# A change to a kernel

A Trainium2 kernel in raw Bass. Each change is traced through the code before it is run; then its result is given, and at the end why.

## The inputs

From the reference program:

~~~python
D_MODEL = 1024
BATCH = 1
SEQ = 2048
DEPTH = 2
DEC_BATCH = 8
DEC_SEQ = 16
PAST_LEN = 128
CHUNK = 64
N_PAST_CHUNKS = 8
PAST_BAND = N_PAST_CHUNKS * CHUNK
BAND = (N_PAST_CHUNKS + 1) * CHUNK
MIX_WIDTH = 3 * D_MODEL // 4
X_WIDTH = D_MODEL // 4
D_INNER = MIX_WIDTH + X_WIDTH
HD_A = 64
H_A = MIX_WIDTH // HD_A
REL_CLIP = 128
DK_B = 128
DV_B = 128
H_B = MIX_WIDTH // DK_B
H_X = 4
HD_X = X_WIDTH // H_X
N_MEM = 256
N_MIXERS = 2
N_A = (DEPTH + 1) // 2
N_B = DEPTH // 2
D_PROJ = 3 * MIX_WIDTH + X_WIDTH + D_INNER
EPS = 1e-6
NEG = -1e30
F32 = jnp.float32
kernel_name = 'hybrid_streaming_encoder_step'
_drawn_inputs = setup_inputs
def setup_inputs(seed: int = 0) -> dict:
    key = jax.random.key(seed)
    ks = jax.random.split(key, 18)
    band_len = min(PAST_BAND, PAST_LEN)
    def nrm(k, shape, s=1.0):
        return s * jax.random.normal(k, shape, F32)
    return {
        'x_prompt': nrm(ks[0], (BATCH, SEQ, D_MODEL)),
        'x_sample': nrm(ks[1], (DEC_BATCH, DEC_SEQ, D_MODEL)),
        'cache_a_k': nrm(ks[2], (N_A, DEC_BATCH, band_len, H_A, HD_A)),
        'cache_a_v': nrm(ks[3], (N_A, DEC_BATCH, band_len, H_A, HD_A)),
        'state_b': nrm(ks[4], (N_B, DEC_BATCH, H_B, DK_B, DV_B), 0.3),
        'cache_mem_k': nrm(ks[5], (DEPTH, DEC_BATCH, N_MEM, H_X, HD_X)),
        'cache_mem_v': nrm(ks[6], (DEPTH, DEC_BATCH, N_MEM, H_X, HD_X)),
        'mem_prompt': nrm(ks[7], (BATCH, N_MEM, D_MODEL)),
        'ln_g': 1.0 + nrm(ks[8], (DEPTH, D_MODEL), 0.02),
        'w_in': nrm(ks[9], (DEPTH, D_MODEL, D_PROJ), D_MODEL ** -0.5),
        'w_out': nrm(ks[10], (DEPTH, D_INNER, D_MODEL), D_INNER ** -0.5),
        'rel_bias_table': nrm(ks[11], (N_A, H_A, 2 * REL_CLIP + 1), 0.5),
        'lower_bounds': nrm(ks[12], (N_B, MIX_WIDTH)),
        'hgrn_norm_g': 1.0 + nrm(ks[13], (N_B, MIX_WIDTH), 0.02),
        'mem_norm_g': 1.0 + nrm(ks[14], (DEPTH, D_MODEL), 0.02),
        'w_mem_kv': nrm(ks[15], (DEPTH, D_MODEL, 2 * X_WIDTH), D_MODEL ** -0.5),
        'final_g': 1.0 + nrm(ks[16], (D_MODEL,), 0.02),
    }
def setup_inputs(seed=0):
    import zlib
    import numpy as np
    out = dict(_drawn_inputs(seed))
    spreads = {}
    factors = {'hgrn_norm_g': 6.024, 'mem_norm_g': 2.773, 'final_g': 2.858}
    for name, (base, spread) in spreads.items():
        noise = np.random.default_rng([zlib.crc32(name.encode()), seed]).standard_normal(out[name].shape)
        drawn = base * np.exp(spread * noise) if base else spread * noise
        out[name] = __import__('jax').numpy.asarray(drawn.astype(out[name].dtype))
    for name, factor in factors.items():
        out[name] = (out[name] * factor).astype(out[name].dtype)
    return out
~~~

## The kernel

This version passes the check below. Parts that the changes do not touch are left out, as marked.

~~~python
from contextlib import ExitStack
import concourse.bass as bass
from concourse import mybir
F32 = mybir.dt.float32
F32R = mybir.dt.float32r
U32 = mybir.dt.uint32
ALU = mybir.AluOpType
ACT = mybir.ActivationFunctionType
AX_X = mybir.AxisListType.X
P = 128
D = 1024
KD = D // P
SEQ = 2048
NT = SEQ // P
TS = NT
NTOK = SEQ + P
SB, SL = 8, 16
MIX = 768
MG = MIX // P
HA, HD = 12, 64
HX = 4
NMEM = 256
XW = HX * HD
NG = (3 * MIX + XW + D) // P
CHUNK = 64
BAND = 640
# ... lines 27 to 29 left out
BIG = 1e30
GQ, GK, GV, GX, GG = 0, MG, 2 * MG, 3 * MG, 3 * MG + 2
BLOCKS = [(0, 512), (512, 512), (1024, 384), (1408, 384), (1792, 384)]
NBLK = len(BLOCKS)
def wait(eng, sem, value):
    if not (isinstance(value, int) and value <= 0):
        eng.wait_ge(sem, value)
# ... lines 37 to 50 left out
        self.nc, self.held, self.ctx, self._software = nc, [], ExitStack(), software
# ... lines 52 to 56 left out
    def software(self, name):
        return self._software.enter_context(self.nc.semaphore(name))
# ... lines 59 to 62 left out
                def _(pool):
                    for s in self.held:
                        pool.sem_clear(s)
# ... lines 66 to 68 left out
        self.sem, self.loads = sem(name), []
    def issue(self, sp):
        for out, src in self.loads:
            sp.dma_start(out, src).then_inc(self.sem, 16)
    def wait(self, eng):
        eng.wait_ge(self.sem, 16 * len(self.loads))
class Chain:
    def __init__(self, eng, sem):
        self.eng, self.sem, self.n = eng, sem, 0
# ... lines 78 to 81 left out
def hybrid_encoder(nc, x_prompt, x_sample, cache_a_k, cache_a_v, state_b, cache_mem_k, cache_mem_v, mem_prompt,
# ... lines 83 to 86 left out
    with top, nc.allow_non_contiguous_dma(reason="channel vectors onto partitions, and the small bias table"):
        def dram(name, shape):
            return nc.dram_tensor(name, shape, F32, kind="Internal").ap()
        def sb_in(ctx):
            return lambda name, shape, dt=F32: ctx.enter_context(nc.sbuf_tensor(name, shape, dt))
        def sb_far_in(ctx):
            return lambda name, shape, dt=F32: ctx.enter_context(nc.sbuf_tensor(name, shape, dt, side="right"))
        def ps_in(ctx):
            return lambda name, shape, dt=F32: ctx.enter_context(nc.psum_tensor(name, shape, dt))
        software = top.enter_context(ExitStack())
        sb = sb_in(top)
        proj = dram("proj", (NG, P, NTOK))
        kgate = dram("kgate", (MG, P, NTOK))
        x_mid = dram("x_mid", (NT + 1, P, D))
        ext = dram("ext", (HA, P, 768))
        ident = sb("ident", [P, P])
# ... lines 103 to 109 left out
        mem_kT = sb("mem_kT", [P, 2, 2, NMEM])
        mem_v = sb("mem_v", [P, 2, 2, XW])
# ... lines 112 to 132 left out
    ident, g_ln, g_mem, g_hgrn, lb, lb1 = (v[n] for n in ("ident", "g_ln", "g_mem", "g_hgrn", "lb", "lb1"))
    neg_half, seqmask, mem_kT, mem_v, ext = (v[n] for n in ("neg_half", "seqmask", "mem_kT", "mem_v", "ext"))
    mem_k_prompt, mem_v_prompt = v["mem_k_prompt"], v["mem_v_prompt"]
    s_cols, s_tab, s_mem, s_ext, s_out = (sem(f"su_{n}") for n in ("cols", "tab", "mem", "ext", "out"))
# ... lines 137 to 139 left out
    s_sq, s_ms, s_rs, s_xn, s_tp, s_ev, s_wg, s_kv, s_kvev, s_kt, s_ktev, s_lbx, s_lbe = (
        sem(f"su_{n}") for n in ("sq", "ms", "rs", "xn", "tp", "ev", "wg", "kv", "kvev", "kt", "ktev", "lbx", "lbe"))
    with ExitStack() as ctx:
        sb, ps = sb_in(ctx), ps_in(ctx)
# ... lines 144 to 149 left out
        rs = sb("rs", [P, 2])
# ... lines 151 to 158 left out
        TP = [ps(f"suTP{i}", [P, 512]) for i in range(4)]
# ... lines 160 to 279 left out
    s_sq, s_ms, s_rs, s_xn, s_tp, s_hi, s_lo = (sem(f"nt{l}_{n}") for n in ("sq", "ms", "rs", "xn", "tp", "hi", "lo"))
    with ExitStack() as ctx:
        sb, ps = sb_in(ctx), ps_in(ctx)
        xt = [sb(f"nt{l}_x{i}", [P, D]) for i in range(4)]
# ... lines 284 to 287 left out
        rs = sb(f"nt{l}_rs", [P, 4])
        TP = [[ps(f"nt{l}_tp{i}{h}", [P, 512]) for h in range(2)] for i in range(2)]
# ... lines 290 to 297 left out
            def _(sp):
                def body(t, p):
                    wait(sp, s_xn, t - 3)
                    sp.dma_start(xt[p][:], x_of(t)).then_inc(s_in[p], 16)
                tiles(sp, body)
                ahead.issue(sp)
# ... lines 304 to 321 left out
            def _(pool):
                def body(t, p):
                    pool.wait_ge(s_ms, t + 1)
                    wait(pool, s_xn, t - 3)
                    nc.gpsimd.tensor_tensor(rs[:, p:p + 1], ms[:, p:p + 1], neg_half[:, 0:1], ALU.pow).then_inc(s_rs, 1)
                tiles(pool, body)
# ... lines 328 to 353 left out
            def _(pe):
                def body(t, p):
                    pe.wait_ge(s_xn, t + 1)
                    wait(pe, s_lo, t * 2 - 2)
                    for k in range(KD):
                        ins = nc.tensor.transpose(TP[p % 2][k // 4][:, (k % 4) * P:(k % 4 + 1) * P],
                                                  xn[p % 2][:, k * P:(k + 1) * P], ident[:])
                        if k % 4 == 3:
                            ins.then_inc(s_tp, 1)
                tiles(pe, body)
# ... lines 364 to 369 left out
    plain, gate, forget = "plain", "gate", "forget"
# ... lines 371 to 376 left out
        sb, ps = sb_in(ctx), ps_in(ctx)
# ... lines 378 to 386 left out
            def _(pool):
                def body(i, _):
                    wait(pool, s_wg, i * 2)
                    pool.dma_start(wraw[:], w_pairs[i]).then_inc(s_w, 16)
                sweep(pool, 1, NG // 2, 1, body)
# ... lines 392 to 407 left out
                def high(c, p):
                    act.wait_ge(s_wg, c + 1)
                    wait(act, s_mm, (c - 1) * NBLK)
                    nc.scalar.copy(wh[p][:], wg[:]).then_inc(s_wh, 1)
# ... lines 412 to 436 left out
                def low(c, p):
                    wait(dve, s_w, (c - p) * 8)
                    wait(dve, s_wl, c)
                    nc.vector.tensor_tensor(wg[:], wraw[:, :, p * P:(p + 1) * P],
                                            g_ln[:, l].unsqueeze(2).to_broadcast([P, KD, P]), ALU.mult).then_inc(s_wg, 1)
                    dve.wait_ge(s_wh, c + 1)
                    nc.vector.tensor_tensor(wl[p][:], wg[:], wh[p][:].bitcast(F32), ALU.subtract).then_inc(s_wl, 1)
# ... lines 444 to 485 left out
    s_tp, s_ev = sem("ko_tp"), sem("ko_ev")
    jobs = [(g, t) for t in range(NT - 4, NT + 1) for g in (GK, GV)]
    with ExitStack() as ctx:
        sb, ps = sb_in(ctx), ps_in(ctx)
        src = [sb(f"ko_src{i}", [P, MG, P]) for i in range(2)]
        dst = [sb(f"ko_dst{i}", [P, MIX]) for i in range(2)]
        TP = [[ps(f"ko_tp{i}{h}", [P, 512]) for h in range(2)] for i in range(2)]
        with nc.Block() as block:
            @block.sync
            def _(sp):
                for n, (g, t) in enumerate(jobs):
                    wait(sp, s_tp, n - 1)
                    sp.dma_start(src[n % 2][:], proj[g:g + MG, :, t * P:(t + 1) * P].rearrange("g p n -> p g n")
                                 ).then_inc(s_in[n % 2], 16)
                    if n == len(jobs) - 4:
                        ahead.issue(sp)
            @block.gpsimd
            def _(pool):
                for n, (g, t) in enumerate(jobs):
                    pool.wait_ge(s_ev, 2 * n + 2)
                    if t == TS:
                        out = (a_k_sample if g == GK else a_v_sample)[0].rearrange("b s h d -> (b s) (h d)")
                    else:
                        r = (t - (NT - 4)) * P
                        out = (a_k_prompt if g == GK else a_v_prompt)[0, 0, r:r + P].rearrange("p h d -> p (h d)")
                    pool.dma_start(out, dst[n % 2][:]).then_inc(s_out[n % 2], 16)
                for i in range(2):
                    pool.wait_ge(s_out[i], 16 * (len(jobs) // 2))
            @block.tensor
            def _(pe):
                for n in range(len(jobs)):
                    pe.wait_ge(s_in[n % 2], 16 * (n // 2 + 1))
                    wait(pe, s_ev, 2 * n - 2)
                    for g in range(MG):
                        ins = nc.tensor.transpose(TP[n % 2][g // 3][:, (g % 3) * P:(g % 3 + 1) * P], src[n % 2][:, g], ident[:])
                    ins.then_inc(s_tp, 1)
            @block.vector
            def _(dve):
                for n in range(len(jobs)):
                    dve.wait_ge(s_tp, n + 1)
                    wait(dve, s_out[n % 2], 16 * (n // 2))
                    for h in range(2):
                        nc.vector.tensor_copy(dst[n % 2][:, h * 384:(h + 1) * 384], TP[n % 2][h][:, 0:384]).then_inc(s_ev, 1)
class Unit:
    def __init__(self, col, tiles, split, score, bias, pv, heads=(0,), at=None):
        self.col, self.tiles, self.split, self.score, self.bias, self.pv = col, tiles, split, score, bias, pv
        self.width = tiles * P
        self.heads = heads
        self.at = at
# ... lines 535 to 537 left out
    for cols, rows, q, k in unit.score:
        ins = nc.tensor.matmul(sc[rows, cols], q, k, start=True, stop=True)
# ... lines 540 to 546 left out
    src = sc if unit.bias is None else se
    w = unit.width // len(unit.heads)
    for i, h in enumerate(unit.heads):
        ins = nc.scalar.activation(se[:, i * w:(i + 1) * w], src[:, i * w:(i + 1) * w], ACT.Exp, bias=minimum[:, i:i + 1],
                                   scale=-1.0, accum_out=total[:, h:h + 1])
# ... lines 552 to 554 left out
        at = tp_cols(unit, i)
        ins = nc.tensor.transpose(tp[:, at:at + P], se[:, i * P:(i + 1) * P], ident[:])
# ... lines 557 to 576 left out
    for n, (rows, i, cols, val) in enumerate(unit.pv):
        col = unit.col + head(i) * HD
        ins = nc.tensor.matmul(ob[rows, col:col + HD], pt[:, i * P + cols.start:i * P + cols.stop], val,
                               start=first[sum_of(rows, i)] == n, stop=last[sum_of(rows, i)] == n)
# ... lines 581 to 586 left out
        g, po = h // 2, HD * (h % 2)
# ... lines 588 to 592 left out
def sample_attention(nc, name, sem, sb_in, ps_in, ident, units_of, loads, o_s, bias_width, ahead, extra=None, later=None,
                     side=None):
    s_ld, s_tp, s_eva, s_evd, s_sc, s_min, s_exp, s_pv, s_rs, s_bias = (
        sem(f"{name}_{n}") for n in ("ld", "tp", "eva", "evd", "sc", "min", "exp", "pv", "rs", "bias"))
    with ExitStack() as ctx:
        sb, ps = sb_in(ctx), ps_in(ctx)
        bufs, dmas, turns = loads(sb)
        se = [sb(f"{name}_se{i}", [P, bias_width]) for i in range(2)]
        pt = [sb(f"{name}_pt{i}", [P, bias_width]) for i in range(2)]
        mn = sb(f"{name}_mn", [P, 16])
        tot = sb(f"{name}_tot", [P, 16])
        rs = sb(f"{name}_rs", [P, 16])
        SC = [ps(f"{name}_SC{i}", [P, 1024]) for i in range(2)]
        TP = ps(f"{name}_TP", [P, 1024])
        OB = ps(f"{name}_OB", [P, 1024])
        units = units_of(bufs)
        U, NR = len(units), len(turns)
# ... lines 610 to 612 left out
            def _(sp):
                for out, src in dmas:
                    sp.dma_start(out, src).then_inc(s_ld, 16)
                if later:
                    later.issue(sp)
                if side:
                    side.sync(sp)
            @block.gpsimd
            def _(pool):
                if side:
                    side.gpsimd(pool)
# ... lines 624 to 633 left out
                def scores(u):
                    wait(pe, s_exp, u - 1)
                    unit_scores(nc, units[u], SC[u % 2]).then_inc(s_sc, 1)
                def values(u):
                    pe.wait_ge(s_eva, NR + u + 1)
                    pe.wait_ge(s_evd, NR + u + 1)
                    unit_pv(nc, units[u], pt[u % 2], OB).then_inc(s_pv, 1)
# ... lines 641 to 657 left out
                def low_min(u):
                    dve.wait_ge(s_sc, u + 1)
                    unit_min(nc, units[u], SC[u % 2], se[u % 2], mn[:, u:u + 1]).then_inc(s_min, 1)
# ... lines 661 to 689 left out
                def exp(u):
                    act.wait_ge(s_min, u + 1)
                    unit_exp(nc, units[u], SC[u % 2], se[u % 2], mn[:, u:u + 1], tot[:, u:u + 1]).then_inc(s_exp, 1)
# ... lines 693 to 706 left out
    score, pv = [], []
    n = tiles - (1 if new is not None else 0)
    for half in range(2):
        rows = slice(64 * half, 64 * half + 64)
        for at in range(0, n * P, 512):
# ... lines 712 to 714 left out
    for half in range(2):
        rows = slice(64 * half, 64 * half + 64)
# ... lines 717 to 729 left out
        rows = slice(b * SL, (b + 1) * SL)
# ... lines 731 to 734 left out
def sample_band(nc, sem, sb_in, ps_in, v, o_s, ahead, later):
    ident, proj, seqmask = v["ident"], v["proj"], v["seqmask"]
# ... lines 737 to 739 left out
    def loads(sb):
# ... lines 741 to 744 left out
        bias = sb("sa_bias", [P, HA, 5 * P])
# ... lines 746 to 752 left out
    def units_of(bufs):
        kT, vals, knew, vnew, q, tb, tn, bias, off, offn = bufs
        return [halves(h, HD * (h % 2), h // 2, q, kT, knew, vals, vnew, 5, 3, bias[:, h], h * HD) for h in range(HA)]
    def extra(bufs, dve, s_bias):
        kT, vals, knew, vnew, q, tb, tn, bias, off, offn = bufs
# ... lines 758 to 775 left out
def sample_cross(nc, l, sem, sb_in, ps_in, v, o_s, ahead, side):
    ident, proj, seqmask = v["ident"], v["proj"], v["seqmask"]
    raw, vals = ahead.raw, ahead.vals
    name = f"sx{l}"
    def loads(sb):
# ... lines 781 to 783 left out
        bias = sb(f"{name}_bias", [P, 4, 2 * P])
# ... lines 785 to 789 left out
    def units_of(bufs):
        kT, vals, q, off, bias = bufs
        flat = bias[:].rearrange("p b n -> p (b n)")
        return [halves(h, HD * (h % 2), h // 2, q, kT, None, vals, None, 8, 4, flat, MIX + h * HD) for h in range(HX)]
    def extra(bufs, dve, s_bias):
        kT, vals, q, off, bias = bufs
# ... lines 796 to 800 left out
def sample_hgrn(nc, sem, sb_in, ps_in, v, o_s, later):
    ident, proj, seqmask, neg_half = v["ident"], v["proj"], v["seqmask"], v["neg_half"]
    tok = slice(SEQ, NTOK)
    LEVELS = 5
    s_ld, s_st, s_tp, s_ev, s_lv, s_cp, s_qz, s_o, s_kz, s_kv, s_s, s_oc, s_sq, s_ms, s_rs, s_out, c_pool, c_dve = (
        sem(f"sh_{n}") for n in ("ld", "st", "tp", "ev", "lv", "cp", "qz", "o", "kz", "kv", "s", "oc", "sq", "ms", "rs",
                                 "out", "cpool", "cdve"))
    with ExitStack() as ctx:
        sb, ps = sb_in(ctx), ps_in(ctx)
# ... lines 810 to 820 left out
        ssq, ms, rs = (sb(f"sh_{n}", [P, MG]) for n in ("ssq", "ms", "rs"))
        SC = [ps(f"sh_SC{i}", [P, 1024]) for i in range(2)]
        TP = ps("sh_TP", [P, 1024])
        OB = ps("sh_OB", [P, 1024])
        with nc.Block() as block:
# ... lines 826 to 869 left out
            def _(act):
                act.wait_ge(s_oc, 1)
                nc.scalar.activation(sq[:], o_s[:, 0:MIX], ACT.Square).then_inc(s_sq, 1)
            @block.vector
            def _(dve):
# ... lines 875 to 878 left out
                for m in (1, 2, 4, 8):
# ... lines 880 to 882 left out
                    tot = two(tm[m], 1)
# ... lines 884 to 890 left out
                dve.wait_ge(s_tp, 1)
                nc.vector.tensor_copy(inat[:].rearrange("p (c n) -> p c n", n=384),
                                      TP[:].rearrange("p (c n) -> p c n", n=512)[:, :, 0:384]).then_inc(s_ev, 1)
                for i in range(LEVELS):
                    dve.wait_ge(s_lv, i + 1)
                    nc.vector.copy_predicated(am[:].rearrange("p (c n) -> p c n", n=P),
                                              masks[:, i:i + 1].bitcast(U32).to_broadcast([P, MG, P]),
                                              SC[i % 2][:, 0:MIX].rearrange("p (h n) -> p h n", n=P)).then_inc(s_cp, 1)
                    dve.wait_ge(s_cp, i + 1)
                dve.wait_ge(s_tp, 2)
                nc.vector.tensor_copy(knat[:].rearrange("p (c n) -> p c n", n=384),
                                      TP[:].rearrange("p (c n) -> p c n", n=512)[:, :, 0:384]).then_inc(s_ev, 1)
                dve.wait_ge(s_ev, 2)
                dve.wait_ge(s_st, 16 * MG)
                for h in range(MG):
# ... lines 906 to 910 left out
                    nc.vector.tensor_tensor(kz[h % 2][:], knat[:, hs].unsqueeze(1).to_broadcast([P, SB, P]),
                                            seqmask[:].unsqueeze(2).to_broadcast([P, SB, P]), ALU.mult).then_inc(s_kz, 1)
# ... lines 913 to 916 left out
                nc.vector.tensor_copy(o_s[:, 512:MIX], OB[:, 512:MIX]).then_inc(s_oc, 1)
                dve.wait_ge(s_sq, 1)
                link(nc.vector.tensor_reduce(ssq[:], sq[:].rearrange("p (h d) -> p h d", d=P), AX_X, ALU.add))
                nc.vector.tensor_scalar(ms[:], ssq[:], 1.0 / P, EPS, ALU.mult, ALU.add).then_inc(s_ms, 1)
                dve.wait_ge(s_rs, 1)
# ... lines 922 to 925 left out
            def _(pe):
                def turn(src):
                    for g in range(MG):
                        at = (g % 3) * P + 512 * (g // 3)
                        ins = nc.tensor.transpose(TP[:, at:at + P], src[:, g * P:(g + 1) * P], ident[:])
                    ins.then_inc(s_tp, 1)
# ... lines 932 to 958 left out
class SplitOutWeights:
    BUFS = 4
    def __init__(self, nc, l, sem, sb, v, woh, wol, bias):
        self.nc, self.l, self.v, self.woh, self.wol, self.bias = nc, l, v, woh, wol, bias
        self.s_in = [sem(f"wo{l}_in{i}") for i in range(self.BUFS)]
        self.s_h, self.s_l, self.s_b = sem(f"wo{l}_h"), sem(f"wo{l}_l"), sem(f"wo{l}_b")
        self.raw = [sb(f"wo{l}_raw{i}", [P, D]) for i in range(self.BUFS)]
    def sync(self, sp):
        for k in range(KD):
            wait(sp, self.s_l, k - self.BUFS + 1)
            sp.dma_start(self.raw[k % self.BUFS][:], self.v["w_out"][self.l, k * P:(k + 1) * P]
                         ).then_inc(self.s_in[k % self.BUFS], 16)
            if k == self.BUFS - 1 and self.bias is not None:
                sp.dma_start(self.bias[:], bass.AP(self.v["ext"].tensor, P - 1, [[767, P], [P * 768, HA], [1, BAND]])
                             ).then_inc(self.s_b, 16)
    def gpsimd(self, pool):
        if self.bias is not None:
            pool.wait_ge(self.s_b, 16)
    def rows(self, u):
        for k in range(KD // HX * u, KD // HX * (u + 1)):
            yield k, self.v["g_hgrn"][:, k:k + 1] if self.l == 1 and k < MG else 1.0
    def scalar(self, act, u):
        for k, g in self.rows(u):
            act.wait_ge(self.s_in[k % self.BUFS], 16 * (k // self.BUFS + 1))
            self.nc.scalar.activation(self.woh[:, k], self.raw[k % self.BUFS][:], ACT.Copy, scale=g).then_inc(self.s_h, 1)
    def vector(self, dve, u):
        for k, g in self.rows(u):
            dve.wait_ge(self.s_h, k + 1)
            self.nc.vector.scalar_tensor_tensor(out=self.wol[:, k], in0=self.raw[k % self.BUFS][:], scalar=g,
                                                in1=self.woh[:, k].bitcast(F32), op0=ALU.mult, op1=ALU.subtract
                                                ).then_inc(self.s_l, 1)
def mix(nc, l, software, sb_in, ps_in, v):
    with ExitStack() as ctx:
        sb = sb_in(ctx)
        o_s = sb(f"o_s{l}", [P, D])
        woh = wol = bias = None
        with ExitStack() as outer:
            sem_l = outer.enter_context(Semaphores(nc, software))
            cross = cross_loads(l, sem_l, v["sb_far_in"](outer), v)
            with ExitStack() as inner:
                if l == 0:
                    band = band_loads(sem_l, sb_in(inner), v)
                    keys_out(nc, sem_l, sb_in, ps_in, v["ident"], v["proj"], v["a_k_prompt"], v["a_v_prompt"],
                             v["a_k_sample"], v["a_v_sample"], band)
                    sample_band(nc, sem_l, sb_in, ps_in, v, o_s, band, cross)
                else:
                    sample_hgrn(nc, sem_l, sb_in, ps_in, v, o_s, cross)
            woh = sb(f"woh{l}", [P, KD, D], F32R)
            wol = sb(f"wol{l}", [P, KD, D], F32R)
            bias = sb("pr_bias", [P, HA, BAND]) if l == 0 else None
# ... lines 1009 to 1015 stand in the diff
    nm = f"pr{l}_"
    U = (HA if band else 0) + 1
    PRE, MID = 1, (0 if band else 1)
    PER_D, PER_A = PRE + 1 + MID + U, PRE + MID + U
    LEVELS = 8
    both = ["tp", "eva", "evd", "sc", "min", "exp", "pv", "rs", "o", "yg", "yh", "yl", "op", "xadd", "ldg"]
    of_layer = (["vc", "kc", "bias"] if band else
                ["out", "ldf", "fsq", "fms", "frs", "fsc", "hst", "hcp", "hv", "ocp", "lv", "cp", "kv", "s", "osq", "oms", "ors", "init"])
    S = {n: sem(nm + n) for n in both + of_layer}
    s_ld = [sem(nm + f"ld{i}") for i in range(2)]
    s_ldk = [sem(nm + f"ldk{i}") for i in range(2 if band else 0)]
    s_ldx = [sem(nm + f"ldx{i}") for i in range(2)]
    s_stx = [sem.software(nm + f"stx{i}") for i in range(2)]
    LOADS = 3 if band else 5
    with ExitStack() as ctx:
        sb, ps = sb_in(ctx), ps_in(ctx)
        xq = [sb(nm + f"xq{i}", [P, 2, P]) for i in range(2)]
        gt = sb(nm + "gate", [P, KD, P])
        xt = [sb(nm + f"x{i}", [P, D]) for i in range(2)]
        se = [sb(nm + f"se{i}", [P, HX * NMEM]) for i in range(min(U, 2))]
        pt = [sb(nm + f"pt{i}", [P, BAND if band else HX * NMEM]) for i in range(min(U, 2))]
        mn = sb(nm + "mn", [P, 16])
        tot = sb(nm + "tot", [P, 16])
        rs = sb(nm + "rs", [P, 16])
        o = sb(nm + "o", [P, D])
        y = sb(nm + "y", [P, D])
        yh = sb(nm + "yh", [P, KD, P], F32R)
        yl = sb(nm + "yl", [P, KD, P], F32R)
        SC = [ps(nm + f"SC{i}", [P, 1024]) for i in range(2)]
        TP = ps(nm + "TP", [P, 1024])
        OB = ps(nm + "OB", [P, 1024])
        tT = sb(nm + "vT", [P, MG, P])
        if band:
            q = [sb(nm + f"q{i}", [P, MG, P]) for i in range(2)]
            kcur, kprev = sb(nm + "kcur", [P, MG, 512]), sb(nm + "kprev", [P, MG, 512])
            vcur, vprev = sb(nm + "vcur", [P, 4, MIX]), sb(nm + "vprev", [P, 4, MIX])
        else:
            qm = {m: sb(nm + f"q{m}", [P, MIX]) for m in (1, 2, 4, 8, 16, 32, 64, 128)}
            km = {m: sb(nm + f"k{m}", [P, MIX]) for m in (2, 4, 8, 16, 32, 64, 128)}
            tm = {m: sb(nm + f"t{m}", [P, MIX // m]) for m in (2, 4, 8, 16, 32, 64, 128)}
            q = [sb(nm + f"q0{i}", [P, MIX]) for i in range(2)]
            k1 = [sb(nm + f"k1{i}", [P, MIX]) for i in range(2)]
            t1 = [sb(nm + f"t1{i}", [P, MIX]) for i in range(2)]
            am = [sb(nm + f"a{i}", [P, MIX]) for i in range(2)]
            masks = sb(nm + "masks", [P, LEVELS, P])
            inat = sb(nm + "inat", [P, MIX])
# ... lines 1062 to 1070 left out
        def units(j, first_block, p):
            out = [cross_unit(xq[p], mem_kT[:, l], mem_v[:, l], HA if band else 0)]
            if band:
# ... lines 1074 to 1077 left out
                for h in range(HA):
                    g, po = h // 2, HD * (h % 2)
                    score, at = [], 0
                    while at < n:
# ... lines 1082 to 1084 left out
                        slot = keys[at][2]
# ... lines 1086 to 1120 left out
        with nc.Block() as block:
            @block.sync
            def _(sp):
                if not band:
                    sp.dma_start(fg[:], bass.AP(v["final_g"].tensor, 0, [[0, P], [1, D]])).then_inc(S["ldf"], 16)
                def cols(g, n, t):
                    return proj[g:g + n, :, bass.ds(t * P, P)].rearrange("g p n -> p g n")
                def body(t, j, b):
                    first = isinstance(b, int)
                    p = j % 2
                    if band:
                        wait(sp, S["sc"], (t - 1) * U)
                        sp.dma_start(xq[p][:], cols(GX, 2, t)).then_inc(s_ld[p], 16)
                        sp.dma_start(q[p][:], cols(GQ, MG, t)).then_inc(s_ld[p], 16)
                    else:
                        wait(sp, S["pv"], t - 1)
# ... lines 1137 to 1188 left out
            def _(pool):
# ... lines 1190 to 1194 left out
                def store(t, p):
                    pool.wait_ge(S["xadd" if band else "out"], t + 1)
                    pool.dma_start(out_of(t), xt[p][:]).then_inc(s_stx[p], 16)
# ... lines 1198 to 1241 left out
            def _(pe):
# ... lines 1243 to 1250 left out
                def project_half(n, c):
                    pe.wait_ge(S["yh"], n * 2 + (c - 1))
                    for low in (False, True):
                        if low:
                            pe.wait_ge(S["yl"], n * 2 + (c - 1))
                        for half in range(2):
                            cols = slice(half * 512, half * 512 + 512)
# ... lines 1258 to 1263 left out
                def body(t, j, b):
# ... lines 1265 to 1268 left out
                    def scores(u):
                        if band:
                            wait(pe, S["exp"], t * U + (u - 1))
                        else:
                            pe.wait_ge(S["cp"], t * 16 + 14)
                        unit_scores(nc, us[u], SC[bank(p, u)]).then_inc(S["sc"], 1)
                    def values(u):
                        pe.wait_ge(S["eva"], a_unit(t, u) + 1)
                        pe.wait_ge(S["evd"], d_unit(t, u) + 1)
                        if u == 0 and has_prev:
                            pe.wait_ge(S["xadd"], t)
                        ins = unit_pv(nc, us[u], pt_of(p, u), OB)
                        if u == U - 1:
                            ins.then_inc(S["pv"], 1)
                    def turn(srcs, n_d, n_a):
                        wait(pe, S["evd"], n_d)
                        wait(pe, S["eva"], n_a)
                        for g in range(MG):
                            at = (g % 3) * P + 512 * (g // 3)
                            ins = nc.tensor.transpose(TP[:, at:at + P], srcs(g), ident[:])
                        ins.then_inc(S["tp"], 1)
# ... lines 1290 to 1408 left out
                def gate(t, sample=False):
                    n = t + 1 if sample else t
                    dve.wait_ge(S["tp"], d_y(t) + (2 if sample else 1))
                    dve.wait_ge(S["ldg"], n * 16)
                    for c in range(2):
                        cs = slice(c * 512, (c + 1) * 512)
                        nc.vector.tensor_tensor(y[:, cs], TP[:, cs], gt[:, 4 * c:4 * c + 4].rearrange("p k n -> p (k n)"),
                                                ALU.mult).then_inc(S["evd" if c else "yg"], 1)
# ... lines 1417 to 1423 left out
                def add(n, p):
                    dve.wait_ge(S["op"], n)
                    dve.wait_ge(s_ldx[p], (n - 1 - p) * 8 + 16)
                    for c in range(2):
                        ins = nc.vector.tensor_tensor(xt[p][:, c * 512:(c + 1) * 512], xt[p][:, c * 512:(c + 1) * 512],
                                                      OB[:, c * 512:(c + 1) * 512], ALU.add)
                    ins.then_inc(S["xadd"], 1)
# ... lines 1431 to 1439 left out
                    def low_min(u):
                        scored = counted(dve, t * U + (u + 1))
                        if band:
                            dve.wait_ge(S["bias"], 1)
                        dve.wait_ge(S["sc"], scored)
                        unit_min(nc, us[u], SC[bank(p, u)], se[bank(p, u)], mn[:, us[u].at]).then_inc(S["min"], 1)
# ... lines 1446 to 1456 left out
                    nc.vector.tensor_copy(dst[:, 384:MIX], TP[:, 512:896]).then_inc(S["evd"], 1)
# ... lines 1458 to 1467 left out
                            unit_evac_high(us[u], nc.vector.tensor_copy, pt_of(p, u), TP).then_inc(S["evd"], 1)
# ... lines 1469 to 1521 left out
                        nc.vector.tensor_copy(knat[:, 384:MIX], TP[:, 512:896]).then_inc(S["evd"], 1)
                        outputs_copy(t)
                        dve.wait_ge(S["tp"], d_unit(t, 0) + 1)
                        unit_evac_high(us[0], nc.vector.tensor_copy, pt[0], TP).then_inc(S["evd"], 1)
# ... lines 1526 to 1549 left out
                def y_high(n, sample=False):
                    act.wait_ge(S["yg"], n)
                    for c in range(2):
                        if c:
                            act.wait_ge(S["evd"], d_y(NT) + 2 if sample else d_y(n) + 1)
                        nc.scalar.copy(yh[:, 4 * c:4 * c + 4].rearrange("p k n -> p (k n)"), y[:, c * 512:(c + 1) * 512]
                                       ).then_inc(S["yh"], 1)
# ... lines 1557 to 1578 left out
                    def exp(u):
                        act.wait_ge(S["min"], t * U + (u + 1))
                        unit_exp(nc, us[u], SC[bank(p, u)], se[bank(p, u)], mn[:, us[u].at], tot[:, us[u].at]
                                 ).then_inc(S["exp"], 1)
# ... lines 1583 to 1638 left out
def kernel(**inputs):
# ... lines 1640 to 1645 left out
    for name in _INS:
        a = _np.ascontiguousarray(inputs[name])
        arrays[f"in_{name}_dram"] = a
        args.append(nc.dram_tensor(f"in_{name}_dram", a.shape, _mybir.dt.from_np(a.dtype), kind="ExternalInput").ap())
    for i, shape in enumerate(_OUTS):
        args.append(nc.dram_tensor(f"out_{i}_dram", shape, F32, kind="ExternalOutput").ap())
# ... lines 1652 to 1654 left out
~~~

## The check

Each version is built for the chip and then run in the instruction-level simulator with its race detector on. The run must end, and the outputs must be finite and agree with the reference within bounds. A version can fail by a data race, a semaphore race, a deadlock, NaN or inf, wrong values, a read of memory that it has not written, or a refusal by the build. The simulator fills memory that was never written with NaN and refuses most reads of bytes that still belong to an earlier tile.

## Change 1, to the kernel above

~~~diff
--- before.py
+++ after.py
@@ -1009,7 +1009,334 @@
             side = SplitOutWeights(nc, l, sem_l, sb_in(outer), v, woh, wol, bias)
             sample_cross(nc, l, sem_l, sb_in, ps_in, v, o_s, cross, side)
         with Semaphores(nc, software) as sem:
-            prompt(nc, l, sem, sb_in, ps_in, v, o_s, woh, wol, bias)
+            (prompt if l else prompt_band)(nc, l, sem, sb_in, ps_in, v, o_s, woh, wol, bias)
+def prompt_band(nc, l, sem, sb_in, ps_in, v, o_s, woh, wol, bias):
+    ident, proj, mem_kT, mem_v = (v[n] for n in ("ident", "proj", "mem_kT", "mem_v"))
+    PAIRS, RING, LOW = KD, 5, 3
+    U_ALL = NT * PAIRS
+    JOBS = NT + 1
+    s_sc, s_min, s_exp, s_rs, s_tp, s_eva, s_evd, s_pv, s_gr = (
+        sem(f"pb_{n}") for n in ("sc", "min", "exp", "rs", "tp", "eva", "evd", "pv", "gr"))
+    s_tv, s_va, s_vd, s_y, s_yh, s_yl, s_op, s_xadd, s_bias, s_ts, s_rb = (
+        sem(f"pb_{n}") for n in ("tv", "va", "vd", "y", "yh", "yl", "op", "xadd", "bias", "ts", "rb"))
+    s_ldq, s_ldk, s_ldv, s_ldg, s_ldx = ([sem(f"pb_{n}{i}") for i in range(2)] for n in ("ldq", "ldk", "ldv", "ldg", "ldx"))
+    s_stx = [sem.software(f"pb_stx{i}") for i in range(2)]
+    with ExitStack() as ctx:
+        sb, ps = sb_in(ctx), ps_in(ctx)
+        q = [sb(f"pb_q{i}", [P, MG, P]) for i in range(2)]
+        xq = [sb(f"pb_xq{i}", [P, 2, P]) for i in range(2)]
+        kring = sb("pb_k", [P, MG, RING * P])
+        vring = sb("pb_v", [P, RING, MIX])
+        tT = sb("pb_vT", [P, MG, P])
+        gt = [sb(f"pb_gate{i}", [P, KD, P]) for i in range(2)]
+        xt = [sb(f"pb_x{i}", [P, D]) for i in range(2)]
+        se = [[sb(f"pb_se{i}{h}", [P, BAND]) for h in range(2)] for i in range(2)]
+        pt = [sb(f"pb_pt{h}", [P, BAND + P]) for h in range(2)]
+        mn = sb("pb_mn", [P, 4])
+        tot = sb("pb_tot", [P, 4])
+        rs = sb("pb_rs", [P, 4])
+        rb = [sb(f"pb_rb{i}", [P, P]) for i in range(2)]
+        y = [sb(f"pb_y{i}", [P, 512]) for i in range(2)]
+        yh = [sb(f"pb_yh{i}", [P, KD, P], F32R) for i in range(2)]
+        yl = [sb(f"pb_yl{i}", [P, KD, P], F32R) for i in range(2)]
+        SC = [ps(f"pb_SC{h}", [P, 1024]) for h in range(2)]
+        TP = ps("pb_TP", [P, 1024])
+        OB = ps("pb_OB", [P, 512])
+        OP = ps("pb_OP", [P, 512])
+        def is_band(p):
+            return p < MG
+        def tiles_of(t, p):
+            return min(t + 1, RING) if is_band(p) else NMEM // P
+        def low_of(n):
+            return min(LOW, (n + 1) // 2)
+        def step(u):
+            return divmod(u, PAIRS)
+        def tile_of(job):
+            return TS if job == 0 else job - 1
+        with nc.Block() as block:
+            @block.sync
+            def _(sp):
+                def cols(g, n, t):
+                    return proj[g:g + n, :, t * P:(t + 1) * P].rearrange("g p n -> p g n")
+                def load_job(j):
+                    wait(sp, s_y, 2 * j - 2)
+                    sp.dma_start(gt[j % 2][:], cols(GG, KD, tile_of(j))).then_inc(s_ldg[j % 2], 16)
+                    wait(sp, s_stx[j % 2], 16 * (j // 2))
+                    sp.dma_start(xt[j % 2][:], v["x_of"](tile_of(j))).then_inc(s_ldx[j % 2], 16)
+                load_job(0)
+                for t in range(NT):
+                    wait(sp, s_sc, 2 * PAIRS * (t - 1))
+                    sp.dma_start(q[t % 2][:], cols(GQ, MG, t)).then_inc(s_ldq[t % 2], 16)
+                    sp.dma_start(xq[t % 2][:], cols(GX, 2, t)).then_inc(s_ldq[t % 2], 16)
+                    wait(sp, s_tv, t)
+                    sp.dma_start(tT[:], cols(GV, MG, t)).then_inc(s_ldv[t % 2], 16)
+                    if t >= RING:
+                        sp.wait_ge(s_sc, 2 * (PAIRS * (t - 1) + MG))
+                    slot = t % RING
+                    sp.dma_start(kring[:, :, slot * P:(slot + 1) * P], cols(GK, MG, t)).then_inc(s_ldk[t % 2], 16)
+                    load_job(t + 1)
+            @block.gpsimd
+            def _(pool):
+                nc.gpsimd.memset(bias[64:P, :, 0:CHUNK], BIG)
+                nc.gpsimd.memset(bias[0:64, :, BAND - CHUNK:], BIG).then_inc(s_bias, 1)
+                def store(job):
+                    pool.wait_ge(s_xadd, 2 * job + 2)
+                    pool.dma_start(v["x_mid"][tile_of(job)], xt[job % 2][:]).then_inc(s_stx[job % 2], 16)
+                def spread(u):
+                    at = 2 * (u % 2)
+                    pool.wait_ge(s_rs, u + 1)
+                    wait(pool, s_tp, 2 * u - 2)
+                    nc.gpsimd.tensor_copy(rb[u % 2][:].rearrange("p (h n) -> p h n", n=HD),
+                                          rs[:, at:at + 2].unsqueeze(2).to_broadcast([P, 2, HD])).then_inc(s_rb, 1)
+                for u in range(U_ALL):
+                    t, p = step(u)
+                    j, n = t + 1, tiles_of(t, p)
+                    spread(u)
+                    if p == 0:
+                        pool.wait_ge(s_ldg[j % 2], 16 * (j // 2 + 1))
+                    pool.wait_ge(s_evd, 2 * u + 2)
+                    nc.gpsimd.tensor_tensor(gt[j % 2][:, p], gt[j % 2][:, p], pt[1][:, n * P:(n + 1) * P], ALU.mult
+                                            ).then_inc(s_gr, 1)
+                    if p == PAIRS - 1:
+                        store(t)
+                store(NT)
+                pool.wait_ge(s_stx[0], 16 * (JOBS - JOBS // 2))
+                pool.wait_ge(s_stx[1], 16 * (JOBS // 2))
+            @block.tensor
+            def _(pe):
+                def scores(u):
+                    t, p = step(u)
+                    if p == 0:
+                        pe.wait_ge(s_ldq[t % 2], 32 * (t // 2 + 1))
+                        pe.wait_ge(s_ldk[t % 2], 16 * (t // 2 + 1))
+                    wait(pe, s_min, 2 * u)
+                    if u and not is_band(step(u - 1)[1]):
+                        pe.wait_ge(s_exp, 2 * u)
+                    pieces = []
+                    if is_band(p):
+                        n, at = tiles_of(t, p), 0
+                        oldest = t + 1 - n
+                        while at < n:
+                            slot = (oldest + at) % RING
+                            size = min(2, n - at, RING - slot, 4 - at if at < 4 else 2)
+                            pieces.append((at, size, slot))
+                            at += size
+                    for h in range(2):
+                        po = HD * h
+                        if not is_band(p):
+                            ins = nc.tensor.matmul(SC[h][:, 0:NMEM], xq[t % 2][po:po + HD, p - MG],
+                                                   mem_kT[po:po + HD, l, p - MG], start=True, stop=True)
+                            ins.then_inc(s_sc, 1)
+                    for i, (at, size, slot) in enumerate(pieces):
+                        for h in range(2):
+                            po = HD * h
+                            ins = nc.tensor.matmul(SC[h][:, at * P:(at + size) * P], q[t % 2][po:po + HD, p],
+                                                   kring[po:po + HD, p, slot * P:(slot + size) * P], start=True, stop=True)
+                            if i == len(pieces) - 1:
+                                ins.then_inc(s_sc, 1)
+                def turn(u, h):
+                    t, p = step(u)
+                    n = tiles_of(t, p)
+                    low = low_of(n)
+                    done = 2 * u + h
+                    pe.wait_ge(s_exp, done + 1)
+                    if h:
+                        pe.wait_ge(s_rb, u + 1)
+                    wait(pe, s_eva, done)
+                    wait(pe, s_evd, done)
+                    turned = 1 if u == 0 else t + 2 if p == MG + 1 and t + 1 < NT else 0
+                    if turned and h == 0:
+                        pe.wait_ge(s_va, turned)
+                        pe.wait_ge(s_vd, turned)
+                    for i in range(n):
+                        at = i * P if i < low else 512 + (i - low) * P
+                        ins = nc.tensor.transpose(TP[:, at:at + P], se[u % 2][h][:, i * P:(i + 1) * P], ident[:])
+                    if h:
+                        at = 512 + (n - low) * P
+                        ins = nc.tensor.transpose(TP[:, at:at + P], rb[u % 2][:], ident[:])
+                    ins.then_inc(s_tp, 1)
+                def values(u):
+                    t, p = step(u)
+                    n = tiles_of(t, p)
+                    pe.wait_ge(s_eva, 2 * u + 2)
+                    pe.wait_ge(s_evd, 2 * u + 2)
+                    if p % 4 == 0:
+                        pe.wait_ge(s_y, 2 * (t + 1) + p // 4)
+                    slot = slice(p % 4 * P, (p % 4 + 1) * P)
+                    for i in range(n):
+                        for h in range(2):
+                            rows = slice(HD * h, HD * h + HD)
+                            if is_band(p):
+                                val = vring[:, (t + 1 - n + i) % RING, (2 * p + h) * HD:(2 * p + h + 1) * HD]
+                            else:
+                                c = 2 * (p - MG) + h
+                                val = mem_v[:, l, i, c * HD:(c + 1) * HD]
+                            ins = nc.tensor.matmul(OB[rows, slot], val, pt[h][:, i * P:(i + 1) * P],
+                                                   start=(i == 0), stop=(i == n - 1))
+                    ins.then_inc(s_pv, 1)
+                def turn_values(t):
+                    pe.wait_ge(s_ldv[t % 2], 16 * (t // 2 + 1))
+                    wait(pe, s_eva, 2 * (PAIRS * (t - 1) + MG + 1))
+                    wait(pe, s_evd, 2 * (PAIRS * (t - 1) + MG + 1))
+                    for g in range(MG):
+                        at = (g % 3) * P + 512 * (g // 3)
+                        ins = nc.tensor.transpose(TP[:, at:at + P], tT[:, g], ident[:])
+                    ins.then_inc(s_tv, 1)
+                def project(job, c):
+                    half, k = divmod(c, KD)
+                    if k == 0:
+                        wait(pe, s_xadd, 2 * job + half)
+                    if k % 4 == 0:
+                        pe.wait_ge(s_yh, 2 * job + k // 4 + 1)
+                        pe.wait_ge(s_yl, 2 * job + k // 4 + 1)
+                    cs = slice(half * 512, half * 512 + 512)
+                    nc.tensor.matmul(OP[:], yh[job % 2][:, k], woh[:, k, cs], start=(k == 0), stop=False)
+                    nc.tensor.matmul(OP[:], yh[job % 2][:, k], wol[:, k, cs], start=False, stop=False)
+                    ins = nc.tensor.matmul(OP[:], yl[job % 2][:, k], woh[:, k, cs], start=False, stop=(k == KD - 1))
+                    if k == KD - 1:
+                        ins.then_inc(s_op, 1)
+                for k in range(KD):
+                    ins = nc.tensor.transpose(TP[:, k * P:(k + 1) * P], o_s[:, k * P:(k + 1) * P], ident[:])
+                ins.then_inc(s_ts, 1)
+                scores(0)
+                pe.wait_ge(s_y, 2)
+                turn_values(0)
+                for u in range(U_ALL):
+                    t, p = step(u)
+                    if u + 1 < U_ALL:
+                        scores(u + 1)
+                    turn(u, 0)
+                    project(t, 2 * p)
+                    turn(u, 1)
+                    project(t, 2 * p + 1)
+                    values(u)
+                    if p == MG and t + 1 < NT:
+                        turn_values(t + 1)
+                for c in range(2 * KD):
+                    project(NT, c)
+            @block.vector
+            def _(dve):
+                def low_min(u, h):
+                    t, p = step(u)
+                    at = 2 * (u % 2) + h
+                    dve.wait_ge(s_sc, 2 * u + h + 1)
+                    if is_band(p):
+                        n = tiles_of(t, p)
+                        nc.vector.tensor_tensor_reduce(se[u % 2][h][:, 0:n * P], SC[h][:, 0:n * P],
+                                                       bias[:, 2 * p + h, (RING - n) * P:], 1.0, 3e38, ALU.add, ALU.min,
+                                                       mn[:, at:at + 1]).then_inc(s_min, 1)
+                    else:
+                        nc.vector.tensor_reduce(mn[:, at:at + 1], SC[h][:, 0:NMEM], AX_X, ALU.min).then_inc(s_min, 1)
+                def inverse(u):
+                    at = 2 * (u % 2)
+                    dve.wait_ge(s_exp, 2 * u + 2)
+                    nc.vector.reciprocal(rs[:, at:at + 2], tot[:, at:at + 2]).then_inc(s_rs, 1)
+                def high(u, h):
+                    t, p = step(u)
+                    n = tiles_of(t, p)
+                    low = low_of(n)
+                    dve.wait_ge(s_tp, 2 * u + h + 1)
+                    if h:
+                        wait(dve, s_gr, u)
+                    width = (n - low + h) * P
+                    if width:
+                        ins = nc.vector.tensor_copy(pt[h][:, low * P:low * P + width], TP[:, 512:512 + width])
+                    else:
+                        ins = nc.vector.memset(pt[h][:, BAND:BAND + 1], 0.0)
+                    ins.then_inc(s_evd, 1)
+                def values_high(t):
+                    dve.wait_ge(s_tv, t + 1)
+                    nc.vector.tensor_copy(vring[:, t % RING, 384:MIX], TP[:, 512:896]).then_inc(s_vd, 1)
+                def gate(job, b, src):
+                    wait(dve, s_yh, 2 * job + b - 1)
+                    nc.vector.tensor_tensor(y[b][:], src, gt[job % 2][:, 4 * b:4 * b + 4].rearrange("p k n -> p (k n)"), ALU.mult
+                                            ).then_inc(s_y, 1)
+                def low_part(job, b):
+                    dve.wait_ge(s_yh, 2 * job + b + 1)
+                    nc.vector.tensor_tensor(yl[job % 2][:, 4 * b:4 * b + 4].rearrange("p k n -> p (k n)"), y[b][:],
+                                            yh[job % 2][:, 4 * b:4 * b + 4].bitcast(F32).rearrange("p k n -> p (k n)"),
+                                            ALU.subtract).then_inc(s_yl, 1)
+                def add(job, half):
+                    dve.wait_ge(s_op, 2 * job + half + 1)
+                    dve.wait_ge(s_ldx[job % 2], 16 * (job // 2 + 1))
+                    cs = slice(half * 512, half * 512 + 512)
+                    nc.vector.tensor_tensor(xt[job % 2][:, cs], xt[job % 2][:, cs], OP[:], ALU.add).then_inc(s_xadd, 1)
+                dve.wait_ge(s_ts, 1)
+                dve.wait_ge(s_ldg[0], 16)
+                for b in range(2):
+                    gate(0, b, TP[:, 512 * b:512 * b + 512])
+                dve.wait_ge(s_bias, 1)
+                low_min(0, 0)
+                low_min(0, 1)
+                for b in range(2):
+                    low_part(0, b)
+                values_high(0)
+                for u in range(U_ALL):
+                    t, p = step(u)
+                    if u + 1 < U_ALL:
+                        low_min(u + 1, 0)
+                    inverse(u)
+                    high(u, 0)
+                    if p % 4 == 0 and u:
+                        low_part(t if p == 0 else t + 1, 1 - p // 4)
+                    if u + 1 < U_ALL:
+                        low_min(u + 1, 1)
+                    high(u, 1)
+                    if p % 4 == 3:
+                        add(t, p // 4)
+                        dve.wait_ge(s_pv, u + 1)
+                        dve.wait_ge(s_gr, u + 1)
+                        gate(t + 1, p // 4, OB[:])
+                    if p == MG and t + 1 < NT:
+                        values_high(t + 1)
+                low_part(NT, 1)
+                add(NT, 0)
+                add(NT, 1)
+            @block.scalar
+            def _(act):
+                def exp(u, h):
+                    t, p = step(u)
+                    at = 2 * (u % 2) + h
+                    act.wait_ge(s_min, 2 * u + h + 1)
+                    if u >= 2:
+                        act.wait_ge(s_rs, u - 1)
+                    if is_band(p):
+                        src, dst = se[u % 2][h][:, 0:tiles_of(t, p) * P], se[u % 2][h][:, 0:tiles_of(t, p) * P]
+                    else:
+                        src, dst = SC[h][:, 0:NMEM], se[u % 2][h][:, 0:NMEM]
+                    nc.scalar.activation(dst, src, ACT.Exp, bias=mn[:, at:at + 1], scale=-1.0,
+                                         accum_out=tot[:, at:at + 1]).then_inc(s_exp, 1)
+                def low(u, h):
+                    t, p = step(u)
+                    at = low_of(tiles_of(t, p)) * P
+                    act.wait_ge(s_tp, 2 * u + h + 1)
+                    nc.scalar.copy(pt[h][:, 0:at], TP[:, 0:at]).then_inc(s_eva, 1)
+                def values_low(t):
+                    act.wait_ge(s_tv, t + 1)
+                    nc.scalar.copy(vring[:, t % RING, 0:384], TP[:, 0:384]).then_inc(s_va, 1)
+                def y_high(job, b):
+                    act.wait_ge(s_y, 2 * job + b + 1)
+                    if job >= 2:
+                        act.wait_ge(s_op, 2 * job - 2)
+                    nc.scalar.copy(yh[job % 2][:, 4 * b:4 * b + 4].rearrange("p k n -> p (k n)"), y[b][:]).then_inc(s_yh, 1)
+                y_high(0, 0)
+                y_high(0, 1)
+                exp(0, 0)
+                exp(0, 1)
+                values_low(0)
+                for u in range(U_ALL):
+                    t, p = step(u)
+                    low(u, 0)
+                    if p % 4 == 0 and u:
+                        y_high(t if p == 0 else t + 1, 1 - p // 4)
+                    if u + 1 < U_ALL:
+                        exp(u + 1, 0)
+                    low(u, 1)
+                    if u + 1 < U_ALL:
+                        exp(u + 1, 1)
+                    if p == MG and t + 1 < NT:
+                        values_low(t + 1)
+                y_high(NT, 1)
 def prompt(nc, l, sem, sb_in, ps_in, v, o_s, woh, wol, bias):
     ident, proj, mem_kT, mem_v, neg_half = (v[n] for n in ("ident", "proj", "mem_kT", "mem_v", "neg_half"))
     band = l == 0
~~~

### Trace

1. Inventory.
- The call in `mix`: layer 0 now runs `prompt_band`, layer 1 still runs `prompt`.
- New semaphores `pb_*`, new SBUF tiles, and PSUM `SC[0..1]` (2 banks each), `TP` (2), `OB` (1), `OP` (1).
- Sync: loads of `q`, `xq`, `tT`, `kring`, `gt`, `xt`.
- Pool: bias masks, `spread`, gate multiply, store.
- PE: `scores`, `turn`, `values`, `turn_values`, `project`.
- DVE and ACT: minima, exponentials, evacuations, gating, splitting, adding.

2. Space. PSUM is 4+2+1+1 = 8 banks, exactly all of them. SBUF in KiB: q 6, xq 2, kring 15, vring 15, tT 3, gt 8, xt 8, se 10, pt 6, rb 1, y 4, yh 8, yl 8, about 94. The replaced band branch held xq 2, gate 4, xt 8, se 8, pt 5, o, y, yh, yl 16, vT 3, q 6, k 24, v 24, about 100. The new set is smaller at the same place, so it fits.

3. Layout of the values. `matmul(OB[rows, slot], val, pt[h]...)` has stationary [128 keys, 64] and moving [128 keys, 128 tokens], giving [64 channels, tokens] at partitions 0 or 64. `rb` holds 1/sum per token over 64 columns for each head; its transpose is [channel, token]. It lands at `512 + (n-low)*P`, and `high(u,1)` copies `n-low+1` tiles to `pt[1]` from `low*P`, so it sits at tile n. For n=5 that is columns 640:768 of a 768-wide tile. Pool multiplies it into `gt[:, p]`, and `gate` multiplies by `OB`. The algebra holds. GpSimd touches only SBUF here, as the PSUM page requires.

4. Do the interleaved groups in `OB` clear each other? The PSUM page of the Trainium skill clears bits per bank and written quadrants. h=0 is quadrants 0–1, h=1 is 2–3. Earlier slots p%4 are finished, and only bits are cleared, never data. Closed.

5. Score pieces. For t=5: n=5, oldest 1, slots 1,2,3,4,0. Pieces: (0,2,slot 1), (2,2,slot 3), (4,1,slot 0). For t=6: oldest 2, slots 2,3,4,0,1: (0,2,2), (2,1,4), (3,1,0), (4,1,1). None crosses column 512 or the ring end. The row tiles h=0 and h=1 write separate banks. Bias slice `(RING-n)*P:` has n*P columns, and the masks cover chunk 2t-8 for upper rows and chunk 2t+1 for lower rows. Right.

6. `SC` reuse. `scores(u)` waits `s_min` 2u, both minima of u-1; after a cross unit, where ACT reads `SC` directly, it also waits `s_exp` 2u. `low_min(u,h)` waits `s_sc` 2u+h+1, and `exp` waits `s_min`, so DVE and ACT never meet on a bank.

7. `se[u%2]`, `mn`, `tot`, `rs`, `rb`. `se` is rewritten after `s_sc` of u; on PE that follows `turn(u-2,·)`, and matmuls finish in program order. `mn` of u-2: `inverse(u-2)` waited both exps earlier on DVE. `tot`: ACT waits `s_rs` u-1. `rs`: before `inverse(u)`, DVE waited `s_tp` 2u, hence `s_rb` u, hence `spread(u-2)`. `rb`: `wait(pool, s_tp, 2 * u - 2)`, which covers `turn(u-2,1)`. All ordered.

8. `TP`. `turn` waits `s_eva` and `s_evd` at 2u+h. `turn_values(t)` waits both at 2*(8(t-1)+7), the evacuations through p=6. The following `turn` at p=7 waits `s_va` and `s_vd` at t+2, and `turn(0,0)` waits 1. The opening transposes of `o_s` are read before `s_y` 2, which PE awaits. With n=1 the h=0 high part has width 0; the memset still increments `s_evd`, so the count holds. In the loop ACT reads bank 0 and DVE bank 1.

9. `pt[1]` against Pool. Can `low(u,1)` overwrite the reciprocal tile still being multiplied? After p=7 (n=2) the tile is columns 256:384, and the next band unit with low=3 writes 0:384 on ACT, which has no `s_gr` wait. ACT waits `s_tp` 2u+2; `turn(u,1)` waits `s_rb` u+1; `spread(u)` follows the multiply of u-1 on Pool. Per-core FIFO means the completion of `spread(u)` on all cores implies the multiply is done. The chain closes it. DVE has its own `wait(dve, s_gr, u)`. PE's reads in `values(u-1)` precede `turn(u,·)`.

10. Rings. `kring` slot t%5 is rewritten after `s_sc` 2*(8(t-1)+6), the last band scores of t-1. `vring` slot t%5 is rewritten at p=6 of tile t-1 after `s_tv`, which PE raises behind `values` of all its band units. First reads of the new slot follow the p=7 wait. `tT`: `wait(sp, s_tv, t)`. `q`: scores of t-2 are finished at 16(t-1).

11. Gate and projection. `load_job(j)` waits `s_y` 2j-2, both gates of j-2, and `s_stx[j%2]` 16*(j//2), the store of j-2. At p=3 of tile t, DVE waits `s_pv` and `s_gr` u+1, then `gate(t+1,0)`, whose `s_yh` 2t+1 covers ACT's earlier read of `y[0]`; the low part's `s_yl` was awaited by PE before that `s_pv`. `values` at p=0 waits `s_y` 2(t+1), at p=4 one more: `OB` is read first. `y_high` waits `s_op` 2job-2; `low_part` follows it, protecting `yl`. `OP` waits `s_xadd` 2job+half. Final stores: 9 even and 8 odd jobs, matching the closing waits.

12. Deadlock. In trip u, PE runs scores(u+1), turn(u,0), project, turn(u,1), project, values(u). DVE runs low_min(u+1,0), inverse(u), high(u,0), low_min(u+1,1), high(u,1). scores(u+1) needs minima of u, issued in trip u-1. turn(u,1) needs spread(u), hence inverse(u), which needs exps of u from trip u-1. Pool at p=7 waits for `add(t,1)`, which needs project(t,15), issued in the same trip before values. project(t,4) at p=2 needs `low_part(t,1)`, done at p=0. `turn_values(t+1)` at p=6 needs `load_job(t+1)`, whose slowest wait is the store of t-1, at the end of tile t-1. Start: `s_y` 2 needs only `s_ts` and `s_ldg[0]`. Tail: low_part(NT,1), project(NT,·), add(NT,·), store(NT). No cycle.

13. DMA semaphores. Each parity semaphore gets its next DMA only after its consumer ran, `s_ldk` included for small t through the `q` wait on `s_sc` 16(t-1). The same-engine dependency on DVE of `y` into `low_part` passes through `s_yh`.

14. Left out: the lines defining `v["x_of"]` and the existing call form of the reducing min; nothing printed contradicts them.

15. Weighing. No fault was found. The riskiest access is ACT's write of `pt[1]` over the reciprocal tile, closed by `pe.wait_ge(s_rb, u + 1)`. The forecast is that the version should pass, with the remaining doubt on the unseen names and operand rules.

Verdict before the run: it passes the check (chance of passing: 84 in 100).

### Result

The version passed the check. It also gave the right result on a Trainium2 chip.

## Why change 1 passed

A near version failed with a data race:

~~~text
PsumBankConflict: PSUM bank conflict (core 0): DVE READ(pb_TP) and the earlier PE WRITE(pb_TP) both use PSUM bank 5, partitions 0-31, and nothing orders them: the earlier instruction is PE instruction #4141 and engine DVE is only synchronized with PE instructions through #4137.
Prior Instruction I-4717 :  PE Matmult out=[dt.float32@pb_TP_set+512:[[1024, 128], [1, 128]]] in=[dt.float32@ident_set:[[128, 128], [1, 128]], dt.float32@pb_se10_set+128:[[640, 128], [1, 128]]] start_tensor_calc=True stop_tensor_calc=True is_transpose=True tile_size=(128, 128) tile_position=(0, 0)  update:S[pb_tp]++1
[cut]
~~~

From that version to this one:

~~~diff
--- before.py
+++ after.py
@@ -1145,7 +1145,8 @@
                     wait(pe, s_eva, done)
                     wait(pe, s_evd, done)
-                    if p == 0 and h == 0:
-                        pe.wait_ge(s_va, t + 1)
-                        pe.wait_ge(s_vd, t + 1)
+                    turned = 1 if u == 0 else t + 2 if p == MG + 1 and t + 1 < NT else 0
+                    if turned and h == 0:
+                        pe.wait_ge(s_va, turned)
+                        pe.wait_ge(s_vd, turned)
                     for i in range(n):
                         at = i * P if i < low else 512 + (i - low) * P
~~~

The fragile place is `TP` between `turn_values(t + 1)`, issued at the end of trip `p == MG`, and the next user of the same banks, `turn` at `p == MG + 1`. ACT and DVE empty the value tiles in `values_low` and `values_high`, and these raise only `s_va` and `s_vd`. The waits on `s_eva` and `s_evd` in `turn(u, 0)` there say nothing about those reads.

This version computes `turned` as `t + 2` at `p == MG + 1`, so PE waits for the copies of tile t+1, the values just transposed. `turn(0, 0)` waits 1 for the first tile.

The near version waited `t + 1` at `p == 0` of the next tile, one unit too late. Its message fits that gap. The PE write at `pb_TP` +512 reads `pb_se10` +128, so it is an odd unit, head 0, second tile placed at 512. That means n = 2 and low = 1, which the cross unit p = 7 has. The DVE read of `pb_TP` bank 5 is likely `values_high`, ordered only behind the earlier transposes.

The rule, from the message and the PSUM page of the Trainium skill: a PE write and a VectorE read of one bank and quadrant must be ordered.

The trace in hindsight. The forecast was right. Step 8 decided it: "The following `turn` at p=7 waits `s_va` and `s_vd` at t+2" is exactly what the near version lacked. Recounted, `turn_values` waits 2*(8(t-1)+7), both evacuations through p = 6. The 94 and 100 KiB sums and the `s_sc`, `s_y`, `s_stx` and 9-and-8 store counts also agree. Step 15 named `pt[1]` as the riskiest access; its chain through `s_rb` holds, but the near failure lay in `TP`. Step 14 rested on left-out lines for `v["x_of"]` and the reducing min; the pass and the chip result settle those doubts.

To carry over. When a second kind of transpose is slipped into a PSUM buffer that a loop already shares, and its evacuations raise semaphores of their own, check that the very next PE write to it is ordered behind those evacuations, here by waits on those semaphores at the count of the tile just written, where the loop's usual waits do not cover them.
